# A change to a kernel

A Trainium2 kernel in raw Bass. Each change is traced through the code before it is run; then its result is given, and at the end why.

## The inputs

From the reference program:

~~~python
D_MODEL = 1024
BATCH = 1
SEQ = 128
DEPTH = 1
DEC_BATCH = 1
DEC_SEQ = 1024
PAST_LEN = 256
GRID_W = 64
CONV_W = D_MODEL // 2
DN_HEADS = 4
DK = 128
DV = 128
QK_W = DN_HEADS * DK
V_W = DN_HEADS * DV
D_MIX = CONV_W + V_W
D_FF = ((8 * D_MODEL // 3 + 127) // 128) * 128
CHUNK = 64
EPS = 1e-6
IN_COLS = 3 * CONV_W + 2 * QK_W + 2 * V_W + 4 * DN_HEADS
kernel_name = "hybrid_conv_gdn_diffusion_step"
_drawn_inputs = setup_inputs
def setup_inputs(seed: int = 0) -> dict:
    key = jax.random.key(seed)
    ks = jax.random.split(key, 24)
    nrm = lambda k, shape, s: jax.random.normal(k, shape, jnp.float32) * s
    dt = jnp.exp(jax.random.uniform(ks[10], (DEPTH, 2, DN_HEADS), jnp.float32,
                                    np.log(1e-3), np.log(1e-1)))
    return {
        "x_prompt": nrm(ks[0], (BATCH, SEQ, D_MODEL), 1.0),
        "x_sample": nrm(ks[1], (DEC_BATCH, DEC_SEQ, D_MODEL), 1.0),
        "state_deltanet": nrm(ks[2], (DEC_BATCH, DEPTH, 2, DN_HEADS, DK, DV), 0.3),
        "c": nrm(ks[3], (DEC_BATCH, D_MODEL), 1.0),
        "c_ctx": nrm(ks[4], (D_MODEL,), 1.0),
        "w_ada": nrm(ks[5], (DEPTH, D_MODEL, 6 * D_MODEL), 0.5 * D_MODEL ** -0.5),
        "b_ada": nrm(ks[6], (DEPTH, 6 * D_MODEL), 0.02),
        "norm1_w": 1.0 + nrm(ks[7], (DEPTH, D_MODEL), 0.02),
        "w_in": nrm(ks[8], (DEPTH, D_MODEL, IN_COLS), D_MODEL ** -0.5),
        "conv_a_w": nrm(ks[9], (DEPTH, 3, CONV_W), 0.5),
        "qkv_conv_w": nrm(ks[11], (DEPTH, 3, 2 * QK_W + V_W), 0.5),
        "a_log": jnp.log(jax.random.uniform(ks[12], (DEPTH, 2, DN_HEADS), jnp.float32, 1.0, 16.0)),
        "dt_bias": dt + jnp.log(-jnp.expm1(-dt)),
        "o_norm_w": 1.0 + nrm(ks[13], (DEPTH, DV), 0.02),
        "w_out": nrm(ks[14], (DEPTH, D_MIX, D_MODEL), D_MIX ** -0.5),
        "norm2_w": 1.0 + nrm(ks[15], (DEPTH, D_MODEL), 0.02),
        "w_up": nrm(ks[16], (DEPTH, D_MODEL, 2 * D_FF), D_MODEL ** -0.5),
        "ffn_conv_w": nrm(ks[17], (DEPTH, 3, 3, D_FF), 1.0 / 3.0),
        "w_down": nrm(ks[18], (DEPTH, D_FF, D_MODEL), D_FF ** -0.5),
        "final_norm_w": 1.0 + nrm(ks[19], (D_MODEL,), 0.02),
    }
def setup_inputs(seed=0):
    import zlib
    import numpy as np
    out = dict(_drawn_inputs(seed))
    spreads = {}
    factors = {'state_deltanet': 2.838, 'o_norm_w': 22.394, 'norm2_w': 8.0, 'final_norm_w': 8.153}
    for name, (base, spread) in spreads.items():
        noise = np.random.default_rng([zlib.crc32(name.encode()), seed]).standard_normal(out[name].shape)
        drawn = base * np.exp(spread * noise) if base else spread * noise
        out[name] = __import__('jax').numpy.asarray(drawn.astype(out[name].dtype))
    for name, factor in factors.items():
        out[name] = (out[name] * factor).astype(out[name].dtype)
    return out
~~~

## The kernel

This version passes the check below. Parts that the changes do not touch are left out, as marked.

~~~python
import numpy as np
import concourse.bass as bass
from concourse import mybir
from concourse.alu_op_type import AluOpType as ALU
F32 = mybir.dt.float32
F32R = mybir.dt.float32r
I32 = mybir.dt.int32
ACT = mybir.ActivationFunctionType
P = 128
D = 1024
KT = D // P
LAT, CTX = 1024, 128
T = LAT + CTX
# ... lines 14 to 34 left out
N_ADA = 48
N_QKV, N_AB, N_CONV, N_GATE = 12, 1, 12, 4
N_Z = N_QKV + N_AB + N_CONV + N_GATE
N_OUT = 8
GROUPS = 5
RAW = 4
U_CONV = N_QKV + N_AB
U_GATE = U_CONV + N_CONV
U_OUT = N_Z
# ... lines 44 to 49 left out
N_UNITS = N_ADA + N_SPLIT
# ... lines 51 to 85 left out
def build(nc, const, preds, xT, s0, wts, y_out, s_out, yc_d, g_d):
# ... lines 87 to 107 left out
    raw = place("raw", [P, RAW, D], F32)
# ... lines 109 to 116 left out
    X = place("X", [P, KT, T], F32, blk(16))
# ... lines 118 to 124 left out
    acc = place("acc", [P, T], F32, blk(30))
# ... lines 126 to 151 left out
    def dplace(name, shape):
        n = 4
        for s in shape[1:]:
            n *= s
        o = doff[0]
        doff[0] += n
        assert doff[0] <= doff[1], name
        return place(name, shape, F32, o)
    for d in range(2):
        b = {}
        b["qkv"] = dplace(f"dqkv{d}", [P, 12, P])
        for nm in ("R1", "R2", "A", "AT", "AT32", "TT", "kbg", "ke", "PT", "U", "QS", "vnew"):
            b[nm] = dplace(f"{nm}{d}", [P, H, P])
        b["WQ"] = dplace(f"WQ{d}", [P, H, 2, P])
        for nm in ("Sa", "Sb"):
            b[nm] = tail_place(f"{nm}{d}", [P, H, P])
        b["QE"], b["Xf"], b["vb"] = b["kbg"], b["A"], b["R1"]
        for nm in ("T", "Tt", "X"):
            b[nm] = dplace(f"{nm}{d}", [P, H, Q])
        b["sc"] = dplace(f"sc_{d}", [P, 32])
        b["cd"] = dplace(f"cd{d}", [P, 8])
        dl.append(b)
    osq = place("osq", [P, H, T], F32, blk(4))
    ors = place("ors", [P, H, T], F32, blk(12))
    og = place("og", [P, H, T], F32, blk(24))
    pH = place("pH", [P, 4, T], F32R, blk(24))
    pL = place("pL", [P, 4, T], F32R, blk(28))
    GS = (ROWS + 2) * (GRID + 2)
    G = place("G", [P, GS + ZC], F32, blk(32))
    fa = place("fa", [P, 2, T], F32, blk(32) + ((GS + ZC) * 4 + 31) // 32 * 32)
    sq2 = place("sq2", [P, 2, T], F32, blk(24))
    rstd2 = place("rstd2", [P, T], F32, blk(26))
    ub2 = place("ub2", [P, 2, T], F32, blk(27))
    ss2 = place("ss2", [P, T], F32, blk(29))
    ss3 = place("ss3", [P, T], F32, blk(5))
    sq3 = place("sq3", [P, 2, T], F32, blk(0))
    rstd3 = place("rstd3", [P, T], F32, blk(2))
    ps = nc.alloc_psum_tensor("ps", [P, 8, 512], F32)
    def mat(name):
        k = C_MAT + MATS.index(name) * P
# ... lines 192 to 201 stand in the diff
    raw_in = [nc.alloc_semaphore(f"raw_in{k}") for k in range(RAW)]
    y_sent = [nc.alloc_semaphore(f"y_sent{b}") for b in range(KT)]
    side_free = [s["side_free0"], s["side_free1"]]
    dot = [0]
    def plain(eng):
        dot[0] += 1
        o = dots[0:1, dot[0]:dot[0] + 1]
        if eng is nc.gpsimd:
            nc.gpsimd.tensor_tensor(o, biases[0:1, 0:1], biases[0:1, 0:1], ALU.add)
        else:
            nc.vector.memset(o, 0.0)
    def units(eng, lo, hi, body):
        n = (hi - lo) // 4
        if n > 1:
            with eng.Fori(0, n) as i:
                for u in range(4):
                    body(i * 4 + (lo + u), lo + u, i)
        else:
            n = 0
        for w in range(lo + 4 * n, hi):
            body(w, w, 0)
    def landed(w4, i):
        return (i + (w4 // RAW + 1)) * 16
    ORDER = {
        "pe": ["gb", "WS0", "kk", "DS0", "qkT", "trA", "WS1", "x0", "DS1", "O",
               "y0", "trk", "x1", "y1", "x2", "y2", "x3", "y3", "x4", "trv", "yt", "u", "wT"],
        "act": ["eg", "e1", "OQ0", "e2", "nc", "at", "xc0", "OQ1", "kbg", "xc1", "ke", "xc2", "xc3", "uc", "wc"],
        "dve": ["cp", "g1", "VN0", "g2", "a", "SU0", "at32", "t0", "t1", "VN1", "tr", "ex", "SU1", "OA", "pt",
                "cp0", "tr0", "ex0", "cp1", "tr1", "ex1", "cp2", "tr2", "ex2", "cp3", "tr3", "ex3", "xf", "vb", "ca"],
        "pool": ["CD", "sc", "qd", "off"],
    }
    STEP, N_STEP = {}, {}
    for e, order in ORDER.items():
        for scan in (False, True):
            part = [n for n in order if n.isupper() == scan]
            N_STEP[e, scan] = 2 * len(part)
            STEP.update({(e, n, d): 2 * k + d + 1 for k, n in enumerate(part) for d in range(2)})
    SEM = {(e, scan): s[("scan_" if scan else "pre_") + e] for e in ORDER for scan in (False, True)
           if N_STEP[e, scan]}
    with nc.Block() as block:
        @block.sync
        def _(sp):
            sp.dma_start(cst[:, 0:C_MAT], const[:, 0:C_MAT]).then_inc(s["cst_in"], 16)
            def load(w, w4, i):
                sp.dma_start(raw[:, w4 % RAW, :], wts[w]).then_inc(raw_in[w4 % RAW], 16)
            for w in range(RAW):
                load(w, w, 0)
            sp.dma_start(cst[:, C_MAT:N_CONST], const[:, C_MAT:N_CONST]).then_inc(s["mat_in"], 16)
            def after_ada(w, w4, i):
                sp.wait_ge(s["ada_used"], w - RAW + 1)
                load(w, w4, i)
            def after_split(w, w4, i):
# ... lines 254 to 263 stand in the diff
                sp.wait_ge(SEM["dve", False], (TT_ - 1) * N_STEP["dve", False] + STEP["dve", "cp", d])
            sp.dma_start(og[:], g_d).then_inc(s["gt_in"], 16)
            sp.dma_start(X[:], xT).then_inc(s["x2_in"], 16)
            sp.wait_ge(SEM["dve", True], TT_ * N_STEP["dve", True])
            for d in range(2):
                sp.dma_start(s_out[:, d, :, :], dl[d]["Sa"][:]).then_inc(s[f"st_out{d}"], 16)
            units(sp, ahead, N_UNITS, after_split)
            for b in range(0, KT, 2):
                sp.wait_ge(s["y_ready"], b + 1)
                sp.dma_start(y_out[:, b, :], X[:, b, :]).then_inc(y_sent[b], 16)
            for b in range(KT):
                sp.wait_ge(y_sent[b], 16)
            for d in range(2):
                sp.wait_ge(s[f"st_out{d}"], 16)
        def delta_run(eng, me, stage, ahead_of_scan=None, between=None):
            def run(tile, parts):
                for name in ORDER[me]:
                    scan = name.isupper()
                    if scan not in parts:
                        continue
                    t = tile if scan else (tile[0], tile[1] + 1)
                    for d in range(2):
                        def after(e, of, dd, back=0):
                            if isinstance(t[0], int) and t[1] < back:
                                return
                            n = N_STEP[e, of.isupper()]
                            eng.wait_ge(SEM[e, of.isupper()], t[0] * n + ((t[1] - back) * n + STEP[e, of, dd]))
                        stage(name, d, t, after).then_inc(SEM[me, scan], 1)
            run((0, -1), (False,))
            if ahead_of_scan:
                ahead_of_scan()
            run((0, 0), (False, True))
            with eng.Fori(1, TT_ - 2) as i:
                run((i, 0), (False, True))
            run((0, TT_ - 2), (False, True))
            if between:
                between()
            run((0, TT_ - 1), (True,))
        def is_context(t):
            return isinstance(t[0], int) and t[1] == TT_ - 1
# ... lines 304 to 332 left out
        def delta_pool(pool):
# ... lines 334 to 356 left out
            pool.wait_ge(s["sc_tab"], 1)
# ... lines 358 to 361 left out
        def delta_act(act):
            A = nc.scalar.activation
            act.wait_ge(s["qkv_done"], N_QKV)
            act.wait_ge(side_free[(N_Z - 1) % 2], (N_Z - 1) // 2 + 1)
            def stage(name, d, t, after):
# ... lines 367 to 379 left out
                if name == "nc":
                    after("dve", "a", d)
                    after("pe", "y3", d, 1)
                    for q in range(0, P, Q):
                        last = A(b["X"][q:q + Q], b["A"][q:q + Q, :, q:q + Q], ACT.Copy)
# ... lines 385 to 400 left out
                if name[:2] == "xc":
                    after("pe", "x" + name[2:], d)
                    return A(b["X"][:], small(P1), ACT.Copy, scale=-1.0)
# ... lines 404 to 421 left out
        def delta_dve(dve):
            V = nc.vector
            dve.wait_ge(s["prd_in"], 16)
            def stage(name, d, t, after):
# ... lines 426 to 454 left out
                if name == "t0":
# ... lines 456 to 459 left out
                    return V.tensor_tensor(b["T"][:], b["X"][:], bh(cst[:, k:k + Q]), ALU.mult)
# ... lines 461 to 483 left out
                    plain(dve)
                    return V.copy_predicated(b["T"][:], bh(prd[:, 2 * l + d, :]), small(P1))
                if name == "vb":
                    after("pe", "trv", d)
                    after("dve", "a", d)
                    return V.tensor_tensor(b["vb"][:], heads(P0), bc(sc[:, BT:BT + 4]), ALU.mult)
                if name == "xf":
                    after("pe", "x4", d)
                    after("pe", "trA", d)
                    return V.tensor_tensor(blocks(b["Xf"][:]), spread(small(P1)), mask4(("OL", "OU")[d]), ALU.mult)
                if name == "ca":
                    after("pe", "yt", d)
                    after("dve", "ex3", d)
                    return V.tensor_tensor(b["TT"][:], b["TT"][:], heads(P1), ALU.add)
                if name == "OA":
                    after("pe", "O", d)
                    after("dve", "OA", 1 - d, 1 - d)
                    plain(dve)
                    oc = cols_of(t, d, 0, P)
                    return V.tensor_tensor(oT[:, :, oc], oT[:, :, oc], heads(S1), ALU.add)
                k = int(name[2])
                c, r = rows(k, d)
                cur, new = (b["Sa"], b["Sb"]) if k == 0 else (b["Sb"], b["Sa"])
                if name[:2] == "VN":
                    after("pe", f"WS{k}", d)
                    after("act", "uc", d)
                    if k == 0:
                        after("pe", "O", d, 1)
                    return V.tensor_tensor(b["vnew"][r], b["U"][r], heads(S1)[r], ALU.subtract)
                if name[:2] == "SU":
                    after("pe", f"DS{k}", d)
                    if k:
                        after("dve", "SU0", d)
                    else:
                        after("dve", "SU1", d, 1)
                        if is_context(t):
                            dve.wait_ge(s["oz"], 3)
                    after("pool", "CD", d)
                    for h in range(H):
                        last = V.scalar_tensor_tensor(new[:, h, :], cur[:, h, :], b["cd"][:, 4 * c + h:4 * c + h + 1],
# ... lines 524 to 530 stand in the diff
                for d in range(2):
                    dve.wait_ge(SEM["dve", True], (TT_ - 1) * N_STEP["dve", True])
                    dve.wait_ge(SEM["pe", True], (TT_ - 1) * N_STEP["pe", True])
                V.memset(dl[0]["Sa"][:], 0.0)
                V.memset(dl[1]["Sa"][:], 0.0).then_inc(s["oz"], 1)
            delta_run(dve, "dve", stage, ahead_of_scan, between)
        def delta_pe(pe):
            M = nc.tensor.matmul
            def stage(name, d, t, after):
                b = dl[d]
                P0, P1, S0, S1 = range(4 * d, 4 * d + 4)
                def four(k, left, right, rows=slice(0, P)):
                    for h in range(H):
                        last = M(ps[:, k, h * P:h * P + P], left[rows, h, :],
                                 right[rows, h, :], start=True, stop=True)
                    return last
                def four_small(k, left, right):
                    for h in range(H):
                        last = M(ps[:, k, h * P:h * P + P], left[:, h, :], right.rearrange("p h n -> p (h n)"),
                                 start=True, stop=True)
                    return last
                def turn(k, x, h0=0):
                    for h in range(H):
                        last = nc.tensor.transpose(ps[:, k, h * P:h * P + P], x[:, h0 + h, :], mat("ident"))
                    return last
                q, k_ = b["qkv"][:, 0:H, :], b["qkv"][:, H:2 * H, :]
                if name == "gb":
                    after("pool", "sc", d)
                    after("act", "uc", d, 1)
                    for h in range(H):
                        last = nc.tensor.transpose(ps[:, P0, h * P:h * P + P],
                                                   b["sc"][:, GG + h:GG + h + 1].broadcast_to([P, P]), mat("ident"))
                    return last
                if name == "kk":
                    after("dve", "cp", d)
                    after("act", "wc", d, 1)
                    return four(P1, k_, k_)
                if name == "qkT":
                    after("dve", "g2", d)
                    return four(P0, k_, q)
# ... lines 571 to 592 left out
                if name[0] == "y":
# ... lines 594 to 596 left out
                    return four_small(P1, b["TT"], b["X"])
# ... lines 598 to 612 left out
                k = int(name[-1])
                c, r = rows(k, d)
                cur = b["Sa"] if k == 0 else b["Sb"]
                if name[:2] == "WS":
                    after("act", "wc", d)
                    after("pool", "qd", d)
                    if k == 0:
                        after("dve", "SU1", d, 1)
                        after("dve", "OA", d, 1)
                        if isinstance(t[0], int) and t[1] == 0:
                            pe.wait_ge(s[f"s0_in{d}"], 16)
                        if is_context(t):
                            pe.wait_ge(s["oz"], 3)
                    else:
                        after("dve", "SU0", d)
                        after("act", "OQ0", d)
                    return four(S1, b["WQ"][:, :, c, :], cur)
                after("dve", f"VN{k}", d)
                after("act", "ke", d)
                return four(S0, b["ke"], b["vnew"], rows=r)
            delta_run(pe, "pe", stage)
        @block.gpsimd
        def _(pool):
            pool.dma_start(prd[:], preds).then_inc(s["prd_in"], 16)
            def low(u, u4):
                pool.wait_ge(s["wh_ready"], u + 1)
                nc.gpsimd.tensor_tensor(wL[:, u4 % 2, :], raw[:, u4 % RAW, :],
                                        wH[:, u4 % 2, :].bitcast(F32), ALU.subtract).then_inc(s["wl_ready"], 1)
            low(0, 0)
            low(1, 1)
            units(pool, 2, U_CONV + 2, lambda u, u4, i: low(u, u4))
            for j in range(4):
                for k in range(3):
                    w = U_CONV + 3 * j + k
                    low(w + 2, w + 2)
                pool.wait_ge(s["yc_high"], j + 1)
                nc.gpsimd.tensor_tensor(ycL[:], ccb[:], ycH[:].bitcast(F32), ALU.subtract).then_inc(s["yc_low"], 1)
                pool.dma_start(yc_d[:, j, :], ycH[:]).then_inc(s["yc_out0"], 16)
                pool.wait_ge(s["yc_low"], j + 1)
                pool.dma_start(yc_d[:, 4 + j, :], ycL[:]).then_inc(s["yc_out1"], 16)
# ... lines 653 to 660 stand in the diff
            for j in range(2):
                pool.dma_start(hH[:, 2 * j:2 * j + 2, :], yc_d[:, 2 * j:2 * j + 2, :]).then_inc(s[f"yH_in{j}"], 16)
                pool.dma_start(hL[:, 2 * j:2 * j + 2, :], yc_d[:, 4 + 2 * j:6 + 2 * j, :]).then_inc(s[f"yL_in{j}"], 16)
            for h in range(H):
                pool.wait_ge(s["mixH"], h + 1)
                nc.gpsimd.tensor_tensor(hL[:, 4 + h, :], oT[:, h, :], hH[:, 4 + h, :].bitcast(F32),
                                        ALU.subtract).then_inc(s["mixL"], 1)
            units(pool, U_OUT + 2, U_FFN + 2, lambda u, u4, i: low(u, u4))
            def p_low(f, slot, cnt):
                pool.wait_ge(s["pH_ready"], cnt)
                nc.gpsimd.tensor_tensor(pL[:, slot, :], fa[:, f % 2, :], pH[:, slot, :].bitcast(F32),
                                        ALU.subtract).then_inc(s["pL_ready"], 1)
            low(U_FFN + 2, U_FFN + 2)
            with pool.Fori(0, GROUPS) as g:
                u0 = U_FFN + 1
                for f in range(4):
                    low(g * 12 + (u0 + 2 * f + 2), u0 + 2 * f + 2)
                    low(g * 12 + (u0 + 2 * f + 3), u0 + 2 * f + 3)
                    if f < 3:
                        p_low(f, f, g * 4 + (f + 1))
                for j in range(4):
                    low(g * 12 + (u0 + 8 + j + 2), u0 + 8 + j + 2)
            for u in range(U_TAIL + 2, N_SPLIT - 1):
                low(u, u)
            p_low(0, 0, 4 * GROUPS + 1)
            low(N_SPLIT - 1, N_SPLIT - 1)
        @block.scalar
        def _(act):
            A = nc.scalar.activation
            act.wait_ge(s["cst_in"], 16)
            act.wait_ge(s["bias_set"], 1)
            for k, col in enumerate((C_C, C_CC)):
                last = A(scT[:, :, k], cst[:, col:col + KT], ACT.Tanh, scale=0.5)
            last.then_inc(s["act_step"], 1)
            def ada_rows(m):
                act.wait_ge(s["ada_used"], 8 * m + 8)
                if m >= 2:
                    act.wait_ge(s["modps_ready"], m - 1)
                for j in range(2):
                    last = A(modrow[:, m % 2, 512 * j:512 * j + 512], ps[0:2, 4 + 2 * (m % 2) + j, :], ACT.Copy)
                last.then_inc(s["modrow_ready"], 1)
            astep = Tally(s["act_step"])
# ... lines 703 to 709 stand in the diff
                if b >= 3:
                    act.wait_ge(s["sq_used"], 6 * k + b - 2)
                if b < KT - 1:
                    A(sqb[:, b % 2, :] if b else total[:], X[:, b, :], ACT.Square).then_inc(s["sq_ready"], 1)
                else:
                    for n in range(NT):
                        c = slice(n * TW, n * TW + TW)
                        A(sqb[:, b % 2, c], X[:, b, c], ACT.Square).then_inc(s["sq_last"], 1)
            def norm_rstd(k, rs, side):
                for n in range(NT):
                    act.wait_ge(s["st_done"], NT * k + n + 1)
                    last = A(rs[:, n * TW:n * TW + TW], bank3(side, n), ACT.Ln, scale=1.0 / D, bias=biases[:, 0:1])
                astep.inc(last)
                act.wait_ge(s["act_step"], astep.value())
                A(rs[:], rs[:], ACT.Exp, scale=-0.5).then_inc(s["rstd_ready"], 1)
            def norm_high(k, ubuf, shift):
                act.wait_ge(s["mod_ready"], 2)
                for b in range(KT):
                    act.wait_ge(s["u_ready"], 8 * k + b + 1)
                    A(hH[:, b, 0:LAT], ubuf[:, b % 2, 0:LAT], ACT.Identity, bias=mod[:, shift * 8 + b, 0:1])
                    A(hH[:, b, LAT:T], ubuf[:, b % 2, LAT:T], ACT.Identity,
                      bias=mod[:, shift * 8 + b, 1:2]).then_inc(s["hH_ready"], 1)
            ada_rows(0)
            ada_rows(1)
            for b in range(KT):
                square(0, b, sq, ss)
                if b == 3:
                    ada_rows(2)
            ada_rows(3)
            norm_rstd(0, rstd, 0)
            norm_high(0, ub, 0)
            ada_rows(4)
            ada_rows(5)
            def high(u, u4, i, done=None):
                act.wait_ge(raw_in[u4 % RAW], landed(u4 + N_ADA, i))
                A(wH[:, u4 % 2, :], raw[:, u4 % RAW, :], ACT.Copy).then_inc(s["wh_ready"], 1)
            high(0, 0, 0)
            high(1, 1, 0)
            def evac_rows(side, dst_s, dst_c, row):
                per = TW // GRID
# ... lines 750 to 756 left out
            act.wait_ge(s["z_init"], 1)
            def qkv_block(b, b4, i):
                act.wait_ge(s["blk_done"], b + 1)
                high(b + 2, b4 + 2, i)
                if b4:
                    act.wait_ge(s["conv_done"], b)
                evac_rows(b4 % 2, zs, zc, 0).then_inc(side_free[b4 % 2], 1)
                act.wait_ge(s["conv_done"], b + 1)
                if b4:
                    act.wait_ge(s["qkv_done"], b)
                A(tb[:], acc[:], ACT.Tanh).then_inc(s["tanh_done"], 1)
# ... lines 768 to 772 left out
            def norm_qk(n):
                act.wait_ge(s["qkv_done"], N_QKV)
# ... lines 775 to 788 left out
            last.then_inc(side_free[b % 2], 1)
            for j in range(4):
                for k in range(3):
# ... lines 792 to 794 left out
                    if k == 0:
                        if j:
                            act.wait_ge(s["yc_out1"], 16 * j)
                        for n in range(NT):
                            last = A(ccb[:, n * TW:n * TW + TW], bank3(b % 2, n), ACT.Copy)
                        last.then_inc(side_free[b % 2], 1)
                    if k == 2:
                        act.wait_ge(side_free[b % 2], b // 2 + 1)
                        act.wait_ge(s["qkv_done"], N_QKV)
                        if j:
                            act.wait_ge(s["yc_out0"], 16 * j)
                        A(ycH[:], ccb[:], ACT.Copy).then_inc(s["yc_high"], 1)
                    if 0 <= b - B_NORM < 2 * H:
                        norm_qk(b - B_NORM)
            def table_exps():
                act.wait_ge(s["abt_ready"], 1)
                ab = ps[:, 6, 0:TT_ * 16].rearrange("p (t c) -> p t c", c=16)
                A(gA[:], ab[:, :, 0:8], ACT.Exp, scale=-1.0).then_inc(s["g_act"], 1)
                act.wait_ge(s["g_dve"], 2)
                A(gL[:], gL[:], ACT.Exp, scale=-1.0)
                A(gC[:], gC[:], ACT.Exp, scale=-1.0).then_inc(s["g_act"], 1)
                act.wait_ge(s["g_act"], 2)
                A(gC[:], gC[:], ACT.Ln, bias=biases[:, 2:3])
                A(gL[:], gL[:], ACT.Ln, bias=biases[:, 2:3])
                A(cst[:, C_ALOG:C_ALOG + 8], cst[:, C_ALOG:C_ALOG + 8], ACT.Exp).then_inc(s["g_act"], 1)
            def table_fields():
                act.wait_ge(s["g_pe"], 1)
                def gp(k):
                    return ps[:, 7, 72 * k:72 * k + 72].rearrange("p (t d h) -> p t d h", d=2, h=H)
                def field(f):
                    return SC[:, :, :, f:f + 4]
                v4 = lambda t: t[:].rearrange("p t (d h) -> p t d h", d=2)
                act.wait_ge(s["g_dve"], 5)
                A(field(GG), gp(0), ACT.Copy)
                A(field(NG), gp(0), ACT.Copy, scale=-1.0)
                A(v4(gB), gp(0), ACT.Exp)
                A(field(KE), gp(1), ACT.Exp)
                A(field(CD0), gp(2), ACT.Exp)
                A(field(CD1), gp(3), ACT.Exp).then_inc(s["g_act"], 1)
            for g in range(N_GATE):
                b = U_GATE + g
                act.wait_ge(s["blk_done"], b + 1)
                high(b + 2, b + 2, 0)
                if g == 0:
                    act.wait_ge(s["yc_out0"], 16 * 4)
                    act.wait_ge(s["yc_low"], 4)
                if g:
                    act.wait_ge(side_free[(b - 1) % 2], (b - 1) // 2 + 1)
                for n in range(NT):
                    last = A(tb[:, n * TW:n * TW + TW], bank3(b % 2, n), ACT.Tanh, scale=0.5)
                last.then_inc(s["tanh_done"], 1)
                if g == 0:
# ... lines 847 to 852 stand in the diff
                A(osq[:, h, :], oT[:, h, :], ACT.Square).then_inc(s["o_sq"], 1)
            for h in range(H):
                act.wait_ge(s["o_st"], h + 1)
                for n in range(NT):
                    last = A(ors[:, h, n * TW:n * TW + TW], bank3(h % 2, n), ACT.Ln, scale=1.0 / P,
                             bias=biases[:, 0:1])
                last.then_inc(s["o_ln"], 1)
            for h in range(H):
                act.wait_ge(s["o_ln"], h + 1)
                A(ors[:, h, :], ors[:, h, :], ACT.Exp, scale=-0.5).then_inc(s["o_rs"], 1)
            for h in range(H):
                act.wait_ge(s["o_m"], h + 1)
                A(hH[:, 4 + h, :], oT[:, h, :], ACT.Copy).then_inc(s["mixH"], 1)
            for b in range(U_OUT, U_FFN):
                act.wait_ge(s["blk_done"], b + 1)
                high(b + 2, b + 2, 0)
                square(1, b - U_OUT, sq2, ss2)
            norm_rstd(1, rstd2, 1)
            norm_high(1, ub2, 3)
            gs = G[:, 0:GS].rearrange("p (r c) -> p r c", c=GRID + 2)
            gc = G[:, GS:GS + ZC]
            act.wait_ge(s["ffn_init"], 1)
            def gt_block(f, side):
                if not isinstance(f, int) or f:
                    act.wait_ge(s["fc_done"], f)
                evac_rows(side, gs, gc, 1).then_inc(side_free[side], 1)
            def gelu(f, f4):
                act.wait_ge(s["fc_done"], f + 1)
                A(fa[:, f4 % 2, :], fa[:, f4 % 2, :], ACT.Gelu_apprx_tanh).then_inc(s["gelu_done"], 1)
            def p_high(f, f4, slot, side, nfree):
                act.wait_ge(side_free[side], nfree)
                A(pH[:, slot, :], fa[:, f4 % 2, :], ACT.Copy).then_inc(s["pH_ready"], 1)
            act.wait_ge(s["blk_done"], B_FFN + 1)
            high(U_FFN + 2, U_FFN + 2, 0)
            gt_block(0, B_FFN % 2)
            with act.Fori(0, GROUPS) as g:
                ub0, b0 = U_FFN + 1, B_FFN + 1
                for f in range(4):
                    act.wait_ge(s["blk_done"], g * 16 + (b0 + 2 * f + 1))
# ... lines 892 to 915 left out
            for b in range(1, KT, 2):
                act.wait_ge(s["y_ready"], b + 1)
                act.dma_start(y_out[:, b, :], X[:, b, :]).then_inc(y_sent[b], 16)
        @block.vector
        def _(dve):
# ... lines 921 to 923 left out
            V.memset(biases[:, 2:3], 1.0).then_inc(s["bias_set"], 1)
            dve.wait_ge(s["cst_in"], 16)
            V.tensor_scalar(wqk[:], cst[:, C_QK:C_QK + 36], 0.5, None, ALU.mult)
            V.tensor_scalar(onw[:], cst[:, C_ON:C_ON + 1], 0.5, None, ALU.mult).then_inc(s["oz"], 1)
            dve.wait_ge(s["act_step"], 1)
            dve.wait_ge(s["oz"], 1)
# ... lines 930 to 945 left out
            def norm_apply(k, scl, ubuf, rs, shift):
                dve.wait_ge(s["rstd_ready"], k + 1)
                def u_of(b):
                    if b >= 2:
                        dve.wait_ge(s["hL_ready"], 8 * k + b - 1)
                    for which, (lo, hi) in enumerate(((0, LAT), (LAT, T))):
                        last = V.scalar_tensor_tensor(ubuf[:, b % 2, lo:hi], X[:, b, lo:hi], scl[:, b, which:which + 1],
# ... lines 953 to 979 left out
            V.memset(zp[:], 0.0).then_inc(s["z_init"], 1)
# ... lines 981 to 983 left out
            acs = acc[:, 0:LAT].rearrange("p (r c) -> p r c", c=GRID)
            def conv3(chain, w, done):
                for tap, first in ((1, True), (0, False), (2, False)):
                    for dst, src in ((acs, zs[:, :, tap:tap + GRID]), (acc[:, LAT:T], zc[:, tap:tap + CTX])):
# ... lines 988 to 995 left out
            def qkv_block(b, b4, chain):
                dve.wait_ge(side_free[b4 % 2], b4 // 2 + 1 if isinstance(b, int) else chain.i * 2 + b4 // 2 + 1)
                if b4:
                    dve.wait_ge(s["qkv_done"], b)
                col = (lambda t: wqk[:, t * 12 + b:t * 12 + b + 1]) if isinstance(b, int) else \
                    (lambda t: wqk[:, bass.ds(b + t * 12, 1)])
                conv3(chain, col, s["conv_done"])
                dve.wait_ge(s["tanh_done"], b + 1)
                dst = QKV[:, b, :] if isinstance(b, int) else QKV[:, bass.ds(b, 1), :]
                src = (lambda t: t[:]) if isinstance(b, int) else (lambda t: t[:].unsqueeze(1))
                V.scalar_tensor_tensor(dst, src(tb), 1.0, src(acc), ALU.add, ALU.mult).then_inc(s["qkv_done"], 1)
# ... lines 1007 to 1019 left out
            for j in range(4):
                b = U_CONV + 3 * j
                dve.wait_ge(s["qkv_done"], N_QKV)
                norm_qk(b)
                dve.wait_ge(side_free[b % 2], b // 2 + 1)
                b += 1
                dve.wait_ge(s["blk_done"], b + 1)
                dve.wait_ge(s["conv_done"], N_QKV + j)
# ... lines 1028 to 1033 left out
                V.tensor_tensor(zc[:, 1:CTX + 1], bank3(b % 2, NT - 1)[:, TW - CTX:TW], ccb[:, LAT:T],
                                ALU.mult).then_inc(side_free[b % 2], 1)
                dve.wait_ge(side_free[b % 2], b // 2 + 1)
                dve.wait_ge(s["qkv_done"], N_QKV)
                if j:
                    dve.wait_ge(side_free[(b - 2) % 2], (b - 2) // 2 + 1)
                norm_qk(b)
                conv3(chain, lambda t: cst[:, C_CA + 4 * t + j:C_CA + 4 * t + j + 1], s["conv_done"])
                b += 1
                dve.wait_ge(s["blk_done"], b + 1)
                dve.wait_ge(s["conv_done"], N_QKV + j + 1)
                for n in range(NT):
                    last = V.tensor_tensor(ccb[:, n * TW:n * TW + TW], bank3(b % 2, n), acc[:, n * TW:n * TW + TW],
                                           ALU.mult)
                last.then_inc(side_free[b % 2], 1)
# ... lines 1049 to 1052 left out
            def table_alpha():
                ab = ps[:, 6, 0:TT_ * 16].rearrange("p (t c) -> p t c", c=16)
                dve.wait_ge(s["g_act"], 1)
                b8 = lambda col: cst[:, col:col + 8].unsqueeze(1).broadcast_to([P, TT_, 8])
                V.tensor_copy(gL[:], ab[:, :, 0:8])
                V.tensor_tensor(gB[:], ab[:, :, 8:16], b8(C_DTB), ALU.add).then_inc(s["g_dve"], 1)
                dve.wait_ge(s["g_dve"], 1)
                V.scalar_tensor_tensor(gC[:], gB[:], -1.0, gB[:], ALU.mult, ALU.max)
                V.scalar_tensor_tensor(gL[:], gL[:], -1.0, gL[:], ALU.mult, ALU.max)
                V.tensor_scalar(gA[:], gA[:], 1.0, None, ALU.add).then_inc(s["g_dve"], 1)
                dve.wait_ge(s["g_dve"], 2)
                dve.wait_ge(s["g_act"], 3)
                V.reciprocal(gA[:], gA[:])
                V.scalar_tensor_tensor(gL[:], ab[:, :, 0:8], 0.0, gL[:], ALU.min, ALU.subtract)
                V.scalar_tensor_tensor(la[:], gB[:], 0.0, gC[:], ALU.max, ALU.add).then_inc(s["g_dve"], 1)
                dve.wait_ge(s["g_dve"], 3)
                V.scalar_tensor_tensor(la[:], la[:], -1.0, b8(C_ALOG), ALU.mult, ALU.mult).then_inc(s["g_dve"], 1)
                dve.wait_ge(s["g_dve"], 4)
                V.tensor_copy(field(BT), v4(gA)).then_inc(s["g_dve"], 1)
            def table_fields():
                dve.wait_ge(s["g_act"], 4)
                V.tensor_tensor(field(BG), v4(gA), v4(gB), ALU.mult)
                V.tensor_tensor(field(GE), field(GG), v4(gL), ALU.add).then_inc(s["sc_tab"], 1)
            for g in range(N_GATE):
                b = U_GATE + g
                dve.wait_ge(s["tanh_done"], N_QKV + g + 1)
                if g:
                    dve.wait_ge(s["gate_out"], 16 * g)
                else:
                    dve.wait_ge(side_free[(b - 1) % 2], (b - 1) // 2 + 1)
                for n in range(NT):
                    last = V.scalar_tensor_tensor(acc[:, n * TW:n * TW + TW], tb[:, n * TW:n * TW + TW], 1.0,
                                                  bank3(b % 2, n), ALU.add, ALU.mult)
                last.then_inc(side_free[b % 2], 1)
# ... lines 1087 to 1099 left out
            def residual(b, side, ob, gate):
                xs = (lambda lo, hi: X[:, ob, lo:hi])
# ... lines 1102 to 1107 left out
                last.then_inc(side_free[side], 1)
# ... lines 1109 to 1115 left out
            dve.wait_ge(side_free[(U_FFN - 1) % 2], (U_FFN - 1) // 2 + 1)
            norm_apply(1, sc2, ub2, rstd2, 3)
            dve.wait_ge(s["hL_ready"], 16)
            V.memset(G[:], 0.0).then_inc(s["ffn_init"], 1)
# ... lines 1120 to 1123 left out
            def conv9(f, f4, side, nfree, beside=None):
                dve.wait_ge(side_free[side], nfree)
# ... lines 1126 to 1149 left out
            def product(f, f4, side, ndone):
# ... lines 1151 to 1155 left out
                last.then_inc(side_free[side], 1)
# ... lines 1157 to 1197 left out
            dve.wait_ge(side_free[(B_TAIL + 10) % 2], (B_TAIL + 10) // 2 + 1)
            dve.wait_ge(s["rstd_ready"], 3)
            for b in range(KT):
                V.scalar_tensor_tensor(X[:, b, :], X[:, b, :], cst[:, C_NF + b:C_NF + b + 1], rstd3[:],
                                       ALU.mult, ALU.mult).then_inc(s["y_ready"], 1)
        @block.tensor
        def _(pe):
            M = nc.tensor.matmul
            def ada(m):
                for kt in range(KT):
                    u = 8 * m + kt
                    pe.wait_ge(raw_in[u % RAW], (u // RAW + 1) * 16)
                    for j in range(2):
                        last = M(ps[0:2, 4 + 2 * (m % 2) + j, :], scT[:, kt, :], raw[:, u % RAW, 512 * j:512 * j + 512],
# ... lines 1212 to 1230 left out
            pe.wait_ge(s["mat_in"], 16)
# ... lines 1232 to 1264 left out
            def model_block(u, u4, free, ready):
                pe.wait_ge(s["wl_ready"], u + 1)
                if free[1] is not None:
                    pe.wait_ge(side_free[free[0]], free[1])
                product_block(free[0], KT, w_of(u4), h_of, ready)
            def model_pair(u, b, ready):
                for k in range(KT):
                    ready(k)
                    for o in range(2):
                        if k == 0:
                            pe.wait_ge(s["wl_ready"], u + o + 1)
                            if b + o >= 2:
                                pe.wait_ge(side_free[(b + o) % 2], (b + o) // 2)
# ... lines 1278 to 1281 left out
            h1_ready = lambda k: pe.wait_ge(s["hL_ready"], k + 1)
            model_pair(0, 0, h1_ready)
            for u in (2, 3):
                model_block(u, u, (u % 2, u // 2), no_wait)
            units(pe, 4, B_NORM, lambda u, u4, i: model_block(u, u4, (u4 % 2, i * 2 + u4 // 2), no_wait))
            model_block(B_NORM, B_NORM, (B_NORM % 2, B_NORM // 2), no_wait)
            def norm_qk(k, n, base):
                if k not in (4, 5, 6):
                    return
                j = k - 4
                m = NT * n + j
                if j == 0:
                    pe.wait_ge(s["qs_ready"], base + (n + 1))
                if n or j == 2 or not isinstance(base, int):
                    pe.wait_ge(s["qs_read"], base * NT + (m - 1))
                M(ps[:, 6 + m % 2, 0:TW], mat("ones"), qn[:, j * TW:j * TW + TW], start=True,
                  stop=True).then_inc(s["qs_done"], 1)
            for half in range(2):
                for v in range(4):
                    n = 4 * half + v
                    u = B_NORM + 1 + n
                    model_block(u, u, (u % 2, u // 2), lambda k, n=n: norm_qk(k, n, 0))
            def table_turn():
                pe.wait_ge(side_free[N_QKV % 2], N_QKV // 2 + 1)
                pe.wait_ge(s["qs_read"], 2 * H * NT)
                for t in range(TT_):
                    last = M(ps[:, 6, 16 * t:16 * t + 16], abT[:, t * P:t * P + P], mat("ident")[0:16, 0:16],
                             start=True, stop=True)
                last.then_inc(s["abt_ready"], 1)
            def table_sums():
                pe.wait_ge(s["g_dve"], 4)
                for d in range(2):
                    for k, m in enumerate((("UI", "LS"), ("LI", "US"))[d]):
                        M(ps[:, 7, 72 * k:72 * k + 72].rearrange("p (t c) -> p t c", c=8)[:, :, 4 * d:4 * d + 4],
                          mat(m), la[:, :, 4 * d:4 * d + 4], start=True, stop=True)
                for k in range(2):
                    last = M(ps[:, 7, 144 + 72 * k:216 + 72 * k], mat(f"CB{k}"), la[:].rearrange("p t c -> p (t c)"),
                             start=True, stop=True)
                last.then_inc(s["g_pe"], 1)
            table = {(0, 4): table_turn, (2, 4): table_sums}
            for g in range(N_GATE):
                u = U_GATE + g
                model_block(u, u, (u % 2, u // 2), lambda k, g=g: table[g, k]() if (g, k) in table else None)
            delta_pe(pe)
            for h in range(H):
                pe.wait_ge(s["o_sq"], h + 1)
                if h >= 2:
                    pe.wait_ge(s["o_ln"], h - 1)
                for n in range(NT):
                    last = M(bank3(h % 2, n), mat("ones"), osq[:, h, n * TW:n * TW + TW], start=True, stop=True)
                last.then_inc(s["o_st"], 1)
            pe.wait_ge(s["o_ln"], H)
            def mix_ready(k):
                if k < 4:
                    pe.wait_ge(s[f"yH_in{k // 2}"], 16)
                    pe.wait_ge(s[f"yL_in{k // 2}"], 16)
                else:
                    pe.wait_ge(s["mixL"], k - 3)
            model_pair(U_OUT, U_OUT, mix_ready)
            for u in range(U_OUT + 2, U_FFN):
                model_block(u, u, (u % 2, u // 2), no_wait)
            pe.wait_ge(side_free[(B_FFN - 2) % 2], (B_FFN - 2) // 2 + 1)
            stats(1, ss2, sq2[:, 1, :], 1)
            pe.wait_ge(s["rstd_ready"], 2)
            model_pair(U_FFN, B_FFN, lambda k: pe.wait_ge(s["hL_ready"], 9 + k))
            def p_of(k):
                return pH[:, k, :], pL[:, k, :]
            def down(u, u4, b, bdyn, fis, width, nlow, nlast, first):
                left = lambda o: lambda w, k: w[:, u4 % 2, (k * width + o) * P:(k * width + o) * P + P]
                pe.wait_ge(s["wl_ready"], u + 1)
                if first:
                    pe.wait_ge(s["pL_ready"], nlow)
                    for o in range(2):
                        pe.wait_ge(side_free[(b + o) % 2], bdyn + (b + o) // 2)
                        for k in range(fis - 1):
                            product_step((b + o) % 2, k, fis, left(o), p_of)
                    pe.wait_ge(s["pL_last"], nlast)
                    for o in range(2):
                        product_step((b + o) % 2, fis - 1, fis, left(o), p_of).then_inc(s["blk_done"], 1)
                for o in range(2 if first else 0, width):
                    pe.wait_ge(side_free[(b + o) % 2], bdyn + (b + o) // 2)
                    product_block((b + o) % 2, fis, left(o), p_of, no_wait)
            with pe.Fori(0, GROUPS) as g:
                for k in range(1, 8):
                    u, b = U_FFN + 1 + k, B_FFN + 1 + k
                    model_block(g * 12 + u, u, (b % 2, g * 8 + b // 2), no_wait)
# ... lines 1368 to 1376 left out
            pe.wait_ge(side_free[(B_TAIL + 9) % 2], (B_TAIL + 9) // 2 + 1)
            stats(2, ss3, sq3[:, 1, :], 1)
def kernel(x_prompt, x_sample, state_deltanet, c, c_ctx, w_ada, b_ada, norm1_w, w_in, conv_a_w, qkv_conv_w,
# ... lines 1380 to 1391 left out
    xT = np.ascontiguousarray(tok.T.reshape(KT, P, T).transpose(1, 0, 2))
# ... lines 1393 to 1407 left out
    us += [blk(g0 + b * P) for b in range(N_GATE)]
# ... lines 1409 to 1422 left out
    ins = {"const": const, "preds": preds.reshape(P, -1, Q), "xT": xT, "s0": s0, "wts": wts}
# ... lines 1424 to 1434 left out
~~~

## The check

Each version is built for the chip and then run in the instruction-level simulator with its race detector on. The run must end, and the outputs must be finite and agree with the reference within bounds. A version can fail by a data race, a semaphore race, a deadlock, NaN or inf, wrong values, a read of memory that it has not written, or a refusal by the build. The simulator fills memory that was never written with NaN and refuses most reads of bytes that still belong to an earlier tile. The race detector takes semaphore waits and drains, with what follows from them, as order. Queue order serves between TensorE's matmuls and transposes, except in the row-tile case below; on another engine it does not order a compute instruction's write after an earlier compute instruction's read, whatever the distance. It also counts as data races, when nothing orders them, two engines on one PSUM bank and 32-partition quadrant, reads included; two matmuls from different row tiles of one tiling mode into one bank and quadrant; and two Pool instructions in which different Q7 cores both read or both write the same 16 partitions, the cores being counted from each operand's start partition. A wait on an engine's compute instruction covers its earlier compute instructions. Most reads of SBUF or PSUM bytes last written under another tensor's name are refused, padding included.

## Change 1, to the kernel above

~~~diff
--- before.py
+++ after.py
@@ -192,10 +192,10 @@
         return cst[:, k:k + P]
     def bank3(side, n):
         return ps[:, 3 * side + n, 0:TW]
-    names = ("cst_in mat_in prd_in x_in x_in1 s0_in0 s0_in1 st_out0 st_out1 bias_set z_init ffn_init oz "
+    names = ("cst_in mat_in prd_in x_in0 x_in1 x_in2 x_in3 s0_in0 s0_in1 st_out0 st_out1 bias_set z_init ffn_init oz "
              "wh_ready wl_ready ada_used modrow_ready modps_ready mod_ready qs_ready qs_done qs_read qr_ready qm_done sc_ready sq_ready "
              "sq_used sq_last st_done rstd_ready u_ready hH_ready hL_ready blk_done side_free0 side_free1 conv_step "
-             "conv_done tanh_done qkv_done yc_out0 yc_out1 yc_high yc_low gate_out abt_ready g_act g_dve g_pe sc_tab pre_pe pre_act pre_dve "
+             "conv_done tanh_done qkv_done yc_out0 yc_out1 yc_high yc_low gate_out gate_last abt_ready g_act g_dve g_pe sc_tab pre_pe pre_act pre_dve "
              "pre_pool scan_pe scan_act scan_dve scan_pool x2_in yH_in0 yH_in1 yL_in0 yL_in1 gt_in o_sq o_st o_ln o_rs o_m mixH mixL fc_done gelu_done "
              "pH_ready pL_ready pL_last y_ready dve_step act_step").split()
     s = {n: nc.alloc_semaphore(n) for n in names}
@@ -254,10 +254,10 @@
                 sp.wait_ge(s["wl_ready"], w - RAW - N_ADA + 1)
                 load(w, w4, i)
             units(sp, RAW, 12, after_ada)
-            sp.dma_start(X[:, 0:4, :], xT[:, 0:4, :]).then_inc(s["x_in"], 16)
-            units(sp, 12, 20, after_ada)
-            sp.dma_start(X[:, 4:8, :], xT[:, 4:8, :]).then_inc(s["x_in1"], 16)
-            units(sp, 20, N_ADA + RAW, after_ada)
+            for q in range(4):
+                sp.dma_start(X[:, 2 * q:2 * q + 2, :], xT[:, 2 * q:2 * q + 2, :]).then_inc(s[f"x_in{q}"], 16)
+                units(sp, 12 + 4 * q, 16 + 4 * q, after_ada)
+            units(sp, 28, N_ADA + RAW, after_ada)
             ahead = N_ADA + U_OUT + 2 + RAW
             units(sp, N_ADA + RAW, ahead, after_split)
             for d in range(2):
@@ -524,7 +524,8 @@
                                                       ps[:, S0, h * P:h * P + P], ALU.mult, ALU.add)
                     return last
             def ahead_of_scan():
-                dve.wait_ge(s["gate_out"], 16 * N_GATE)
+                dve.wait_ge(s["gate_out"], 16 * (N_GATE - 1))
+                dve.wait_ge(s["gate_last"], 16)
                 V.memset(oT[:], 0.0).then_inc(s["oz"], 1)
                 dve.wait_ge(s["oz"], 2)
             def between():
@@ -653,8 +654,9 @@
             for g in range(N_GATE):
                 w = U_GATE + g
                 low(w + 2, w + 2)
-                pool.wait_ge(side_free[w % 2], w // 2 + 1)
-                pool.dma_start(g_d[:, g, :], acc[:]).then_inc(s["gate_out"], 16)
+                if g < N_GATE - 1:
+                    pool.wait_ge(side_free[w % 2], w // 2 + 1)
+                    pool.dma_start(g_d[:, g, :], acc[:]).then_inc(s["gate_out"], 16)
             delta_pool(pool)
             for (e, scan), sem in SEM.items():
                 pool.wait_ge(sem, TT_ * N_STEP[e, scan])
@@ -703,7 +705,7 @@
             astep.n = 1
             def square(k, b, sqb, total):
                 if k == 0:
-                    act.wait_ge(s["x_in"] if b < 4 else s["x_in1"], 16)
+                    act.wait_ge(s[f"x_in{b // 2}"], 16)
                 else:
                     xb = (U_OUT, B_TAIL + 3)[k - 1] + b
                     act.wait_ge(side_free[xb % 2], xb // 2 + 1)
@@ -847,6 +849,8 @@
                     table_exps()
                 if g == 2:
                     table_fields()
+            act.wait_ge(side_free[(N_Z - 1) % 2], (N_Z - 1) // 2 + 1)
+            act.dma_start(g_d[:, N_GATE - 1, :], acc[:]).then_inc(s["gate_last"], 16)
             delta_act(act)
             act.wait_ge(SEM["dve", True], TT_ * N_STEP["dve", True])
             for h in range(H):
~~~

### Trace

1. Hunks in order:
   - Names: `x_in` goes; `x_in0`, `x_in2`, `x_in3` and `gate_last` come.
   - SP: X is loaded as four two-block pieces, each followed by four weight loads; the tail loop starts at 28.
   - DVE `ahead_of_scan`: one wait on `gate_out` for 64 becomes `gate_out` 48 plus `gate_last` 16.
   - Pool: the store of gate 3 goes, together with its wait on `side_free`.
   - ACT `square`: the wait names `x_in{b // 2}`.
   - ACT before `delta_act`: a wait on `side_free`, then a DMA of `acc` to `g_d[:, 3, :]`.

2. Semaphore count. The list grows by three. It holds 82 names, plus 4 `raw_in` and 8 `y_sent`, under the 256 on the core, of which some are reserved.

3. SP weight sequence. `units(sp, RAW, 12, ...)` gives n = 2, a loop over 4..11. For q = 0, `units(sp, 12, 16)` has n = 1, so the else branch sets n = 0 and `range(12, 16)` runs unrolled. q = 1 gives 16..19, q = 2 gives 20..23, q = 3 gives 24..27. Then `units(sp, 28, 52)` has n = 6 and covers 28..51. Every unit 4..51 is loaded once. In the loop w4 is 28..31, so w4 % 4 = 0..3 matches w % 4. Each load still waits `ada_used` at w - 3, so the slot's reader is finished.

4. X coverage. Slices 0:2, 2:4, 4:6 and 6:8 cover all eight blocks. Source and destination shapes are both [128, 2, 1152]. Each piece has its own semaphore, incremented once by 16, so no two in-flight DMAs share a count. The skill's DMA page makes the full 16 the sign that all data landed.

5. Does every reader of X wait for its piece? `square(0, b)` waits x_in0 for b = 0, 1; x_in1 for 2, 3; x_in2 for 4, 5; x_in3 for 6, 7. Block 7 is read by the column loop after the same wait. DVE reads X in `norm_apply` only after `rstd_ready` 1, which ACT posts after all eight squares and so after all four waits. The printed lines name no other user of the old `x_in`; lines 930 to 945 are left out.

6. Could the later pieces close a cycle? Piece 0 follows load 11 (`ada_used` 8), piece 1 follows load 15 (12), piece 2 follows load 19 (16), piece 3 follows load 23 (20). ACT has passed `ada_rows(1)`, which needs `ada_used` 16, before any square, so pieces 0 to 2 can be issued by then. After square 3, ACT runs `ada_rows(2)`, waiting for 24. That needs loads up to 23. Load 15 follows piece 0 and load 19 follows piece 1, but neither piece waits on ACT. ada(2) on PE reuses the banks of ada(0), whose rows ACT copied in `ada_rows(0)`. Piece 3 then lacks nothing when ACT reaches square 6. No cycle.

7. Gate store on ACT. N_Z = 29, so the wait is `side_free0` >= 15. Even blocks 0, 2, ..., 28 give 15 increments, and the last is DVE's write of `acc` for b = 28: `last.then_inc(side_free[b % 2], 1)`. A wait on a DVE instruction covers its earlier ones, so all `acc` pieces are complete. `delta_act` opens with the same wait, so no new kind of count is formed. An ACT DMA from SBUF to DRAM without cast or accumulate is legal on the hardware generator.

8. Counts of `gate_out`. Pool now stores g = 0, 1, 2, final value 48. DVE waits 16, 32, 48 at g = 1, 2, 3 before overwriting `acc`, all reachable. `ahead_of_scan` waits 16 * 3 = 48. Any remaining printed wait for 64? None; lines 334 to 361 of `delta_pool` are only partly printed.

9. Who reuses `acc` after the new DMA is issued? Until `gate_last` reaches 16, DVE runs only the tile 0 pre stages. Before the change, the Pool DMA of `acc` could equally be in flight then, since DVE waited for it at the same point. The same buffers are written by the same stages. The memset of `oT` follows both waits. Completion is taken from the semaphore, not from queue issue.

10. Readers of `g_d`. SP loads `og` from `g_d` after `SEM["dve", False]` reaches the `cp` of tile TT_ - 1 = 8. DVE does that step after `ahead_of_scan`, where it waited `gate_out` 48 and `gate_last` 16. Both writers are ordered before the read, and the slices 0..2 and 3 are disjoint.

11. The removed Pool wait. Pool used to enter `delta_pool` only after DVE had finished block 28. Now it may enter after `low(30, 30)`. Does that let the first Pool stage `sc` overwrite something still read? The `dplace` buffers of one direction total 6144 + 12 * 2048 + 4096 + 3 * 512 + 128 + 32 = 36512 bytes; two take 73024. The 16 blocks of 4608 bytes that `hH` and `hL` need are 73728, so an overlay there is plausible. PE reads them for block 28.

12. That suspicion has a chain. `low(30, 30)` waits `wh_ready` 31. ACT posts it in `high(b + 2, b + 2, 0)` for b = 28, after `act.wait_ge(s["blk_done"], b + 1)`, 29. So all matmuls of block 28 are complete before Pool goes on. The table input has `pool.wait_ge(s["sc_tab"], 1)`. What can still run is the tanh into `tb` and DVE's reads of `tb` and writes of `acc`. By step 9 `acc` is outside the buffers of the pre stages. Whether `sc` lies under `tb` is in left-out placement lines. `qd` uses the copied q, which DVE makes after block 28; its waits are not printed.

13. Weighing. The riskiest place is Pool's earlier entry to the delta work; the `wh_ready` 31 wait closes it for the matmul operands, and only an unseen overlap with `tb` would open it. The new `acc` DMA is closed by `side_free0` >= 15 before and `gate_last` after. No printed line shows a fault, so the forecast is that the version passes.

Verdict before the run: it passes the check (chance of passing: 86 in 100).

### Result

The version failed with a data race.

~~~text
PsumBankConflict: PSUM bank conflict (core 0): PE WRITE(ps) and the earlier Activation READ(ps) both use PSUM bank 0, partitions 0-31, and nothing orders them: the earlier instruction is Activation instruction #216 and engine PE is only synchronized with Activation instructions through #215.
Prior Instruction I-1218 : ACT Activation wait:S[side_free1]>=14 out=[dt.float32@tb_73_set:[[1152, 128], [1, 384]]] in=[dt.float32@ps_set:[[4096, 128], [1, 384]], 0, 0.5, 0] func=ActivationFunctionType.Tanh 
Current Instruction I-6387 :  PE Matmult wait:S[pre_pool]>=1 out=[dt.float32@ps_set:[[4096, 128], [1, 128]]] in=[dt.float32@cst_49_set+353:[[2497, 128], [1, 128]], dt.float32@sc_0_105_set:[[32, 128], [0, 128]]] start_tensor_calc=True stop_tensor_calc=True is_transpose=True tile_size=(128, 128) tile_position=(0, 0) 
~~~

## Trying a fix

The message pairs ACT's I-1218, Activation #216, with PE's I-6387 on PSUM bank 0. I-1218 is the first `Tanh` of gate g = 3, b = 28: it waits `side_free1` >= 14 and reads 384 columns of `bank3(0, 0)`. I-6387 is the first transpose of stage `gb`, d = 0, waiting only `pre_pool` >= 1. In the preamble `gb` waits on Pool's `sc` alone. Pool's last wait now comes through `low(30, 30)`, hence from ACT's `high(30, 30, 0)`, which stands just before #216 and matches #215. The change set this off by putting Pool's `side_free[w % 2]` wait under `if g < N_GATE - 1:`. A repair must order `gb` after ACT's and DVE's reads of block 28. A wait on PE would serve too, but Pool's wait also keeps `sc` behind the last gate.

~~~diff
--- before.py
+++ after.py
@@ -655,6 +655,6 @@
                 w = U_GATE + g
                 low(w + 2, w + 2)
+                pool.wait_ge(side_free[w % 2], w // 2 + 1)
                 if g < N_GATE - 1:
-                    pool.wait_ge(side_free[w % 2], w // 2 + 1)
                     pool.dma_start(g_d[:, g, :], acc[:]).then_inc(s["gate_out"], 16)
             delta_pool(pool)
~~~

For g = 3 Pool waits `side_free0` >= 15, which DVE posts after its reads of banks 0 to 2; DVE itself follows `tanh_done`, so ACT's reads are covered. `sc` and then `gb` inherit that order, as before the change. The count is the one ACT already waits for, and DVE's block 28 needs nothing later from Pool, so no cycle forms. The remaining risk is a hidden fault around the store on ACT or the split X loads; both looked closed. Chance of passing: 92 in 100.

The patched version passed the check.

The run confirms that Pool's wait orders the reads of block 28 before `gb`; the patched version was not run on a chip. The patch cures the fault and keeps ACT's store and the split X loads, which no run tested alone. It gives up Pool's earlier entry to `sc`. "Pool's last wait now comes through `low(30, 30)`" is false: `pool.wait_ge(s["sc_tab"], 1)` comes later.

## Why change 1 failed

A count protects every access that its poster finished or waited for, not only the buffer that the waiting DMA reads. Pool's wait for w = 28 stood for the store of `acc`, but the same count also released PSUM banks 0 to 2. Before the change that release reached PE through Pool's queue order and `pre_pool`.

A chip is exposed too: the Trainium skill's PSUM page has a TensorE write and a ScalarE read on one bank and quadrant raise `PSUM_COLLISION` when they overlap.

The trace in hindsight. Step 12 went wrong. It lists what can still run as "the tanh into `tb` and DVE's reads of `tb` and writes of `acc`". Both instructions also read PSUM: `bank3(b % 2, n)` stands in the tanh and in DVE's product. Step 11 had asked only about SBUF overlays of Pool's own stages, and no step visited PE's first stage, which rests on Pool's.

The `wh_ready` 31 chain in step 12 proves that PE's matmuls of block 28 finished, not that their output was read.

Step 13 named Pool's earlier entry as the riskiest place, yet closed it for matmul operands and said that only an unseen overlap with `tb` would open it, which is false. Its "No printed line shows a fault" is false too: the tanh's read of `bank3(b % 2, n)`, the transposes of `gb` into `P0` and their lone preamble wait on `sc` are all printed. Step 12 also takes `acc` as outside the pre-stage buffers from step 9, which shows only that the same buffers are used as before. The patched version puts Pool's wait back, and the store stays on ACT.

To carry over. When a wait leaves an engine, whether it is dropped or moves with its DMA, list which later instructions on every engine were ordered through the old wait. Include the first writers of the PSUM banks whose readers that count covered.
